# A change to a kernel

A Trainium2 kernel in raw Bass. Each change is traced through the code before it is run; then its result is given, and at the end why.

## The inputs

From the reference program:

~~~python
D_MODEL = 2048
BATCH = 1
SEQ = 256
DEPTH = 2
MEM_LEN = 256
MEM_HEADS = 4
MEM_HEAD_DIM = 128
MEM_WIDTH = MEM_HEADS * MEM_HEAD_DIM
MIX_WIDTH = D_MODEL - MEM_WIDTH
POOL_WINDOWS = (2, 4, 8, 16)
N_POOL_GROUPS = len(POOL_WINDOWS)
POOL_GROUP_DIM = MIX_WIDTH // N_POOL_GROUPS
DIFF_HEADS = 12
DIFF_QK_DIM = 64
DIFF_V_DIM = 2 * DIFF_QK_DIM
ROPE_DIM = DIFF_QK_DIM // 4
ROPE_THETA = 500000.0
Q_BLOCK = 128
D_FF = 5632
CONV_WIDTH = 3
LN_EPS = 1e-5
RMS_EPS = 1e-6
DEEPNORM_ALPHA = (2.0 * DEPTH) ** 0.25
DEEPNORM_BETA = (8.0 * DEPTH) ** -0.25
N_POOL_LAYERS = (DEPTH + 1) // 2
N_DIFF_LAYERS = DEPTH // 2
POOL_IN_WIDTH = MIX_WIDTH + MEM_WIDTH
DIFF_IN_WIDTH = 3 * MIX_WIDTH + MEM_WIDTH
kernel_name = 'hybrid_pool_diffattn_deepnorm'
~~~

The reference program's inputs, by name, type and shape:

~~~text
x: float32 [1, 256, 2048]
mem: float32 [1, 256, 2048]
positions: int32 [1, 256]
pool_w_in: float32 [1, 2048, 2048]
pool_w: float32 [1, 4, 384, 384]
pool_scale: float32 [1, 1536]
diff_w_in: float32 [1, 2048, 5120]
diff_lambda_q1: float32 [1, 64]
diff_lambda_k1: float32 [1, 64]
diff_lambda_q2: float32 [1, 64]
diff_lambda_k2: float32 [1, 64]
diff_subln_g: float32 [1, 128]
mem_w_kv: float32 [2, 2048, 1024]
w_out: float32 [2, 2048, 2048]
ln1_g: float32 [2, 2048]
ln1_b: float32 [2, 2048]
ffn_w_up: float32 [2, 2048, 11264]
ffn_conv_w: float32 [2, 3, 11264]
ffn_conv_b: float32 [2, 11264]
ffn_w_down: float32 [2, 5632, 2048]
ln2_g: float32 [2, 2048]
ln2_b: float32 [2, 2048]
~~~

## The kernel

This version passes the check below. Parts that the changes do not touch are left out, as marked.

~~~python
import math
from contextlib import ExitStack
import numpy as np
import concourse.bass as bass
from concourse import mybir
F32 = mybir.dt.float32
F32R = mybir.dt.float32r
I32 = mybir.dt.int32
ALU = mybir.AluOpType
ACT = mybir.ActivationFunctionType
AX = mybir.AxisListType
P = 128
DEPTH = 2
S = 256
# ... lines 15 to 32 left out
PIECE = 4
# ... lines 34 to 37 left out
FF_CHUNKS = D_FF // CHUNK
# ... lines 39 to 68 left out
POOL_ENDS = [[f(POOL_KT.index(kt) for kt in range(GROUP_T * g, GROUP_T * g + GROUP_T)) for f in (min, max)] for g in range(4)]
POOL_BANK = (3, 2, 7, 6, 5, 4)
QK_PAIRS = [(w, half) for w in DIFF_ORDER if w == 9 or w < 6 for half in range(2)]
QK_SLOT = [4 * DIFF_ORDER.index(w) + 5 + half for w, half in QK_PAIRS]
# ... lines 73 to 76 left out
SCORE_SLOT = [4 * DIFF_ORDER.index(3 + h // 4) + 7 + h % 4 for h in range(HEADS)]
# ... lines 78 to 91 left out
class Stream:
    def __init__(self, before, chunks, pieces, width=CHUNK, apart=0):
        self.chunks, self.pieces, self.width, self.apart = chunks, pieces, width, apart
        self.first = before.first + before.chunks * before.pieces if before else 0
        self.uses = [len(range(s, pieces, SLOTS)) for s in range(SLOTS)]
        self.loads = [before.loads[s] + before.chunks * before.uses[s] - (s < before.apart) if before else 0 for s in range(SLOTS)]
        self.half0 = (before.half0 + before.pieces) % HALVES if before else 0
        self.tail = pieces % SLOTS != 0 or (before is not None and before.pieces % SLOTS != 0)
    def granule(self, c, k, j):
        return c * (self.pieces * PIECE) + ((self.first + k) * PIECE + j)
# ... lines 102 to 104 left out
    def slot_split(self, c, k):
        back = 3 if self.tail and k < 3 else SLOTS
        return self.granule(c, k - back, PIECE)
    def split_at(self, k, j):
        return (self.half0 + k) % HALVES * PIECE + j
    def split_free(self, c, k, j):
        back = HALVES * PIECE
        if self.pieces % HALVES and k < HALVES and not (isinstance(c, int) and c == 0):
            back = PIECE if k == 0 else 3 * PIECE
        return self.granule(c, k, j) - back + 1
    def used(self, c):
        return self.granule(c, self.pieces, 0)
class Order:
    def __init__(self, eng, sem):
        self.eng, self.sem, self.count, self.steps = eng, sem, 0, 0
# ... lines 120 to 128 left out
def build(nc, a):
    ctx = ExitStack()
    def sb(name, shape, dt=F32, stack=ctx):
        return stack.enter_context(nc.sbuf_tensor(name, shape, dt))
    def sem(name):
        return ctx.enter_context(nc.semaphore(name))
    sb("split_margin", [P, SPLIT_MARGIN])
    raw = sb("raw", [P, SLOTS, PIECE * CHUNK])
# ... lines 137 to 142 left out
    def region(name, parts):
        stack = ExitStack()
        made = [sb(f"{name}_{n}", shape, dt, stack) for n, shape, dt in parts]
        stack.close()
        return made
# ... lines 148 to 161 left out
        ("kv", [P, 4, 512], F32), ("probs", [P, 2, TT, S], F32),
        ("scores", [P, TT, 2, S], F32), ("square", [P, 2 * TT, P], F32), ("rot", [P, 4, 128], F32)])
    held_split = [(f"w_{x}", [P, PIECE, CHUNK], F32R) for x in ("hi", "lo")]
    apart = ("apart", [P, APART], F32)
    pair_split = [(f"w_{x}", [P, 2, CHUNK], F32R) for x in ("hi", "lo")]
    _, _, _, _, up_hi2, up_lo2 = region("up_pair", [split_x, margin, ("act", [P, FF_T - 2 * PIECE - 5, 2, S], F32R), apart] + pair_split)
    _, _, _, _, _, _, _, kv_hi2, kv_lo2 = region("kv_head", [
        split_x, margin, ("kv", [P, 8, 512], F32), ("qmT", [P, MEM_HEADS, S], F32), ("moving_margin", [P, MOVING_MARGIN], F32),
        ("memT", [P, KT, 2, S], F32R), ("apart", [P, POOL_APART], F32)] + pair_split)
    head_split = [(f"w_{x}", [P, HEAD, CHUNK], F32R) for x in ("hi", "lo")]
    _, _, next_hi, next_lo, held_hi, held_lo, turned, rows = region("next", [split_x, margin] + head_split + [
        ("held_" + n, shape, dt) for n, shape, dt in held_split] + [("tokens", [P, TT, CHUNK], F32), ("rows", [P, 2, ROWS], F32)])
    _, _, _, next_raw = region("next_from", [split_x, margin, head_split[0], ("raw", [P, HEAD, CHUNK], F32)])
    out_gb, _, last_hi, last_lo = region("last", [("gb", [P, 2, D], F32), margin] + held_split)
    sb("regions", [P, (KT + FF_T) * 2 * S + STATIONARY_MARGIN])
    table = sb("table", [P, DEPTH, TABLE])
    ident = sb("ident", [P, P])
    mask = sb("mask", [P, 3, P])
    ident_r = sb("ident_r", [P, P], F32R)
    mask_r = sb("mask_r", [P, P], F32R)
    stats = sb("stats", [P, TT, 8, 6])
    mean_var = sb("mean_var", [P, TT, 2])
    rs1 = sb("rs1", [P, TT, 4])
    eps = sb("eps", [P, 2])
    rs_v = sb("rs_v", [P, TT, HEADS])
    rs_y = sb("rs_y", [P, TT, HEADS])
    rs_t = sb("rs_t", [P, TT, HEADS])
    rs_u = sb("rs_u", [P, TT, HEADS])
    mx = sb("mx", [P, 16])
    sums = sb("sums", [P, 16])
    recip = sb("recip", [P, HEADS, TT, 2])
    fold = sb("fold", [P, TT])
    lam_in = sb("lam_in", [P, 4, QK])
    lam = sb("lam", [P, 4])
    subln = sb("subln", [P, 1])
    steps16 = sb("steps16", [P, PAD], I32)
    pool_fix = sb("pool_fix", [P, len(WINDOWS), PAD])
    pos_i = sb("pos_i", [P, TT], I32)
    trig = sb("trig", [P, 7, TT, ROPE_HALF])
    acc = ctx.enter_context(nc.psum_tensor("acc", [P, 8, 512], F32))
    kv1_dram = nc.dram_tensor("kv1_dram", [P, 4, 512], F32, kind="Internal").ap()
    qmT = (qmT0, qmT1)
    normed_x = (xT, x_rows)
    probs = (probs0, probs1)
    kv = (kvbuf, kv1)
    def apart_at(st, c, k, j):
        return st in split_apart and isinstance(c, int) and (c, k, j // 2) == split_apart[st][2]
    def is_held(st, c, k):
# ... lines 210 to 215 stand in the diff
        return s_down0.granule(3, 4, 0) if st is s_diff else s_out[s_up.index(st)].used(0)
    def raw_place(st, c, k, j):
        if from_first(st, c):
            return first[:, PIECE * k + j, 0:CHUNK]
        if is_head(st, c, k):
            return next_raw[:, PIECE * k + j, :]
        return raw[:, k % SLOTS, j * CHUNK:j * CHUNK + st.width]
    def split_place(st, c, k, j):
        if is_head(st, c, k):
            return next_hi[:, PIECE * k + j, :], next_lo[:, PIECE * k + j, :]
        if is_held(st, c, k):
            hi, lo = (last_hi, last_lo) if st is s_down1 else (held_hi, held_lo)
            return hi[:, j, :], lo[:, j, :]
        if apart_at(st, c, k, j):
            hi, lo = split_apart[st][0:2]
            return hi[:, j % 2, :], lo[:, j % 2, :]
        at = st.split_at(k, j)
        return w_hi[:, at, 0:st.width], w_lo[:, at, 0:st.width]
    def bank(b, lo, hi):
        if isinstance(b, int):
            return acc[:, b, lo:hi]
        return acc[:, bass.ds(b, 1), lo:hi].rearrange("p a n -> p (a n)")
    def two(ap):
        return ap.rearrange("p (k s) -> p k s", k=2)
    def stage_place(b):
        return conv[:, b // 2 % 2, b % 2, :]
    s_kv = Stream(None, 4, 4, apart=SLOTS)
    s_pool_in = Stream(s_kv, 4, 4)
    s_pool_w = Stream(s_pool_in, 1, 3, MIX // 4)
    s_out0 = Stream(s_pool_w, 4, 4)
    s_up0 = Stream(s_out0, 2 * FF_CHUNKS, 4, apart=HEAD // PIECE)
    s_down0 = Stream(s_up0, 4, FF_T // PIECE)
    s_diff = Stream(s_down0, DIFF_W // CHUNK, 4, apart=HEAD // PIECE)
    s_out1 = Stream(s_diff, 4, 4)
    s_up1 = Stream(s_out1, 2 * FF_CHUNKS, 4, apart=HEAD // PIECE)
    s_down1 = Stream(s_up1, 4, FF_T // PIECE)
    split_apart = {s_kv: (kv_hi2, kv_lo2, (0, 0, 0)), s_pool_in: (pool_hi2, pool_lo2, (2, 2, 1)),
                   s_up0: (up_hi2, up_lo2, (1, 3, 1)), s_up1: (up_hi2, up_lo2, (1, 3, 1))}
    s_out, s_up, s_down = (s_out0, s_out1), (s_up0, s_up1), (s_down0, s_down1)
    normed_streams = (s_up0, s_diff, s_up1)
# ... lines 256 to 261 stand in the diff
    x_loaded, x_tok_loaded = [sem(f"x_loaded{i}") for i in range(4)], sem("x_tok_loaded")
    table_loaded, small_loaded = sem("table_loaded"), sem("small_loaded")
    zeroed, ident_made, steps_made, pads_made = sem("zeroed"), sem("ident_made"), sem("steps_made"), sem("pads_made")
    rounded, blank_made = sem("rounded"), sem("blank_made")
    pool_evacuated, pool_diffed, dT_hi, dT_made = sem("pool_evacuated"), sem("pool_diffed"), sem("dT_hi"), sem("dT_made")
    qm_evacuated = sem("qm_evacuated")
    kv_evacuated = sem("kv_evacuated")
    kv1_stored, kv1_loaded = sem("kv1_stored"), sem("kv1_loaded")
    dve_order = sem("dve_order")
    out_gb_loaded = sem("out_gb_loaded")
    stages = ["x", "mem", "ln1_0", "ln2_0", "ln1_1", "pool_mix", "diff_mix", "mem_o0", "mem_o1"]
    banked = {s: sem(f"{s}_banked") for s in stages}
    scaled = {s: sem(f"{s}_scaled") for s in stages}
    hi_split = {s: sem(f"{s}_hi_split") for s in stages}
    split = {s: sem(f"{s}_split") for s in stages}
    head_loaded = [sem(f"head_loaded{k}") for k in range(HEAD // PIECE)]
    rows_loaded, norm_made, rest_made = sem("rows_loaded"), sem("norm_made"), sem("rest_made")
    eps_made, var_made, root_made = sem("eps_made"), sem("var_made"), sem("root_made")
    up_copied, up_turned = sem("up_copied"), sem("up_turned")
    mem_scored = [sem(f"mem_scored{l}") for l in range(2)]
    mem_shifted = [sem(f"mem_shifted{l}") for l in range(2)]
    mem_exped = [sem(f"mem_exped{l}") for l in range(2)]
    mem_probs = [sem(f"mem_probs{l}") for l in range(2)]
    mem_pT = [sem(f"mem_pT{l}") for l in range(2)]
    mem_pT_copied = [sem(f"mem_pT_copied{l}") for l in range(2)]
    mem_o_made = [sem(f"mem_o_made{l}") for l in range(2)]
    mem_o_copied = [sem(f"mem_o_copied{l}") for l in range(2)]
    z_made = [[sem(f"z_made{l}{n}") for n in range(2)] for l in range(2)]
    tokens0_summed, tokens1_half = sem("tokens0_summed"), sem("tokens1_half")
    gb_loaded, gb_free = sem("gb_loaded"), sem("gb_free")
    tap_now = [[sem(f"tap_now{l}{s}") for s in range(2)] for l in range(2)]
    conv_made = [[sem(f"conv_made{l}{s}") for s in range(2)] for l in range(2)]
    silu_made = [sem(f"silu_made{l}") for l in range(2)]
    product_made = [sem(f"product_made{l}") for l in range(2)]
    act_hi = [sem(f"act_hi{l}") for l in range(2)]
    act_made = [sem(f"act_made{l}") for l in range(2)]
    h_evacuated = sem("h_evacuated")
    trig_arg, trig_made = sem("trig_arg"), sem("trig_made")
    lam_sum, lam_exp = sem("lam_sum"), sem("lam_exp")
    rotated, qk_banked, qk_copied = sem("rotated"), sem("qk_banked"), sem("qk_copied")
    scored, shifted, exped, mixed, masked = sem("scored"), sem("shifted"), sem("exped"), sem("mixed"), sem("masked")
    att_T, att_copied, o_made, squared = sem("att_T"), sem("att_copied"), sem("o_made"), sem("squared")
    o_normed = sem("o_normed")
    out_made, out_stored = sem("out_made"), sem("out_stored")
    scale_made, diag_made, out_centred, out_scaled, out_copied = (sem(x) for x in ("scale_made", "diag_made", "out_centred", "out_scaled", "out_copied"))
    block = ctx.enter_context(nc.Block())
    @block.sync
    def _(sp):
        def load_piece(st, c, k, w, col, piece=None):
            r = (k if piece is None else piece) * PIECE * P
            src = w[r:r + PIECE * P, bass.ds(col, st.width)].rearrange("(j p) n -> p j n", p=P)
            if is_head(st, c, k):
                sp.wait_ge(granule_used, head_free(st))
                sp.dma_start(next_raw[:, PIECE * k:PIECE * k + PIECE, :], src).then_inc(head_loaded[k], 16)
# ... lines 316 to 322 stand in the diff
            for k in range(st.pieces):
                load_piece(st, c, k, w, col, pieces[k] if pieces else None)
        def load_rows(l, n, n_ln, c):
            sp.wait_ge(gb_free, 2 * n_ln + 1 + c)
            for i, name in enumerate((f"ln{n + 1}_g", f"ln{n + 1}_b")):
                sp.dma_start(gb[:, i, :], a[name][l:l + 1, bass.ds(c * CHUNK + ROWS, CHUNK)].broadcast_to([P, CHUNK])).then_inc(gb_loaded, 16)
        def load_head_rows(l, n):
            sp.wait_ge(granule_used, s_down0.granule(3, 8, 0) if n == 1 else s_out[l].used(0))
            for i, name in enumerate((f"ln{n + 1}_g", f"ln{n + 1}_b")):
                sp.dma_start(rows[:, i, :], a[name][l:l + 1, 0:ROWS].broadcast_to([P, ROWS])).then_inc(rows_loaded, 16)
        for (lo, hi), loaded in zip(FIRST_PARTS, first_loaded):
            sp.dma_start(first[:, lo:hi, :], a["first"][:, lo:hi, :]).then_inc(loaded, 16)
        for k in range(4):
            load_piece(s_kv, 1, k, a["mem_w_kv"][0], CHUNK)
            sp.dma_start(x_raw[:, 4 * k:4 * k + 4, :], a["x_T"][:, 4 * k:4 * k + 4, :]).then_inc(x_loaded[k], 16)
        sp.dma_start(table[:, :, :], a["table"][:, :, :]).then_inc(table_loaded, 16)
        for i, name in enumerate(("diff_lambda_q1", "diff_lambda_q2", "diff_lambda_k1", "diff_lambda_k2")):
            sp.dma_start(lam_in[:, i, :], a[name][0:1, :].broadcast_to([P, QK])).then_inc(small_loaded, 16)
        sp.dma_start(subln[:, :], a["diff_subln_g"].rearrange("a p -> p a")).then_inc(small_loaded, 16)
        for t in range(TT):
            sp.dma_start(pos_i[:, t:t + 1], a["positions"][0:1, t * P:(t + 1) * P].rearrange("a p -> p a")).then_inc(small_loaded, 16)
        for c in range(2, 4):
            load_chunk(s_kv, c, a["mem_w_kv"][1], (c - 2) * CHUNK)
        sp.dma_start(x_tok[:, :, :], a["x"][0].rearrange("(t p) n -> p t n", p=P)).then_inc(x_tok_loaded, 16)
        for c in range(4):
            load_chunk(s_pool_in, c, a["pool_w_in"][0], POOL_ORDER[c] * CHUNK)
            if c == 1:
                sp.wait_ge(kv_evacuated, 4)
                sp.dma_start(kv1_dram[:, :, :], kvbuf[:, 4:8, :]).then_inc(kv1_stored, 16)
        load_chunk(s_pool_w, 0, a["pool_w"][0].rearrange("g r n -> (g r) n"), 0, POOL_W_PIECES)
        for l in range(DEPTH):
            if l == 1:
                for c in range(DIFF_W // CHUNK):
                    for k in range(4):
                        load_piece(s_diff, c, k, a["diff_w_in"][0], DIFF_ORDER[c] * CHUNK, OUT_PIECES[1][k] if c == DIFF_LAST else None)
                        if (c, k) == (0, 1):
                            load_head_rows(0, 1)
                        if k == 3 and 0 < c < 3:
                            load_rows(0, 1, 1, c - 1)
                    if c == 0:
                        sp.wait_ge(kv1_stored, 16)
                        sp.wait_ge(granule_used, s_down[0].used(3))
                        sp.dma_start(kv1[:, :, :], kv1_dram[:, :, :]).then_inc(kv1_loaded, 16)
            for c in range(4):
                load_chunk(s_out[l], c, a["w_out"][l], c * CHUNK, OUT_PIECES[1 if c == 3 else l])
            def load_pair(g):
                load_chunk(s_up[l], 2 * g, a["ffn_w_up"][l], g * CHUNK)
                load_chunk(s_up[l], 2 * g + 1, a["ffn_w_up"][l], g * CHUNK + D_FF)
            for k in range(4):
                load_piece(s_up[l], 0, k, a["ffn_w_up"][l], 0)
                if k == 1:
                    load_head_rows(l, 0)
            load_chunk(s_up[l], 1, a["ffn_w_up"][l], D_FF)
            load_rows(l, 0, 2 * l, 0)
            load_pair(1)
            load_rows(l, 0, 2 * l, 1)
            with nc.sync.Fori(2, FF_CHUNKS) as g:
                load_pair(g)
            load_chunk(s_down[l], 0, a["ffn_w_down"][l], 0)
            if l == 1:
                sp.wait_ge(granule_used, s_up[1].used(2 * FF_CHUNKS - 1))
                for i, name in enumerate(("ln2_g", "ln2_b")):
                    sp.dma_start(out_gb[:, i, :], a[name][1:2, :].broadcast_to([P, D])).then_inc(out_gb_loaded, 16)
            with nc.sync.Fori(1, 4) as c:
                load_chunk(s_down[l], c, a["ffn_w_down"][l], c * CHUNK)
        out_rows = a["out"][0].rearrange("(t p) n -> p t n", p=P)
        made = [0, 0]
        for t, cols, by in OUT_PARTS:
            made[by] += 1
            sp.wait_ge((out_made, out_copied)[by], made[by])
            sp.dma_start(out_rows[:, t, cols], x_tok[:, t, cols]).then_inc(out_stored, 16)
        sp.wait_ge(out_stored, 16 * (len(OUT_PARTS) + 1))
    @block.gpsimd
    def _(pool):
        nc.gpsimd.memset(ident[:, :], 0.0).then_inc(zeroed, 1)
        nc.gpsimd.memset(mask[:, :, :], 0.0).then_inc(zeroed, 1)
        pool.wait_ge(zeroed, 2)
        nc.gpsimd.affine_select(out=ident[:, :], in_=ident[:, :], compare_op=ALU.not_equal, fill=1.0,
                                base=0, pattern=[[-1, P]], channel_multiplier=1).then_inc(ident_made, 1)
        for t in (0, 2):
            ins = nc.gpsimd.affine_select(out=mask[:, t, :], in_=mask[:, t, :], compare_op=ALU.is_ge, fill=MASKED,
                                          base=0, pattern=[[-1, P]], channel_multiplier=1)
        ins.then_inc(ident_made, 1)
        nc.gpsimd.iota(steps16[:, :], pattern=[[1, PAD]], base=1, channel_multiplier=0).then_inc(steps_made, 1)
# ... lines 407 to 412 stand in the diff
            if j == 0 and is_head(st, c, k):
                act_e.wait_ge(head_loaded[k], 16 * (normed_streams.index(st) + 1))
            elif j == 0 and not from_first(st, c):
                act_e.wait_ge(piece_loaded[k % SLOTS], st.loaded(c, k))
            hi, _ = split_place(st, c, k, j)
            free = st.split_free(c, k, j)
            if st in normed_streams and isinstance(c, int) and c == 0:
                free = head_free(st) if is_head(st, c, k) else st.granule(0, 0, 0)
            if st in s_up and apart_at(st, c, k, j):
                free = s_out[s_up.index(st)].used(0)
            if is_held(st, c, k):
                free = st.used(0) if st in s_out else s_down0.granule(3, 6, 0) if st is s_down0 else s_up1.used(2 * FF_CHUNKS - 1)
            if not (isinstance(free, int) and free <= 0):
                act_e.wait_ge(granule_used, free)
            nc.scalar.activation(hi, raw_place(st, c, k, j), ACT.Copy).then_inc(hi_made, 1)
        def hi_piece(st, c, k):
            for j in range(PIECE):
                hi_granule(st, c, k, j)
        def split_hi(stage, b, dst, kt0, src, before=0):
            if src == "staged":
                act_e.wait_ge(scaled[stage], b + 1 - before)
                src = stage_place(b)
            else:
                act_e.wait_ge(banked[stage], b + 1)
            nc.scalar.activation(dst[:, kt0:kt0 + 2, 0, :], two(src), ACT.Copy).then_inc(hi_split[stage], 1)
        def root_table():
            act_e.wait_ge(eps_made, 1)
            nc.scalar.activation(eps[:, 1:2], eps[:, 0:1], ACT.Sqrt)
        def root(n_ln, t):
            act_e.wait_ge(var_made, 2 * n_ln + 1 + t)
            nc.scalar.activation(rs1[:, t, 3:4], mean_var[:, t, 1:2], ACT.Sqrt, bias=eps[:, 0:1]).then_inc(root_made, 1)
        def first_chunk(st, l, n):
            stage, n_ln, x = f"ln{n + 1}_{l}", 2 * l + n, normed_x[n]
            def hi_of(t, kt0, kts, b, made):
                act_e.wait_ge(banked[stage], made)
                nc.scalar.activation(x[:, kt0:kt0 + kts, 0, t * P:(t + 1) * P], acc[:, b, 0:kts * P].rearrange("p (k s) -> p k s", k=kts),
                                     ACT.Copy).then_inc(hi_split[stage], 1)
            def rest(t):
                act_e.wait_ge(norm_made, 2 * n_ln + 1 + t)
                nc.scalar.activation(x_tok[:, t, ROWS:D], x_tok[:, t, ROWS:D], ACT.Identity,
                                     bias=rs1[:, t, 2:3], scale=rs1[:, t, 1:2]).then_inc(rest_made, 1)
            def split_bank(b):
                act_e.wait_ge(banked[stage], b + 2)
                for f in range(2):
                    gain = LN_COL + 2 * n * KT + 2 * b + f
                    ins = nc.scalar.activation(stage_place(b)[:, f * S:(f + 1) * S], acc[:, b, f * S:(f + 1) * S], ACT.Identity,
                                               bias=table[:, l, gain + KT:gain + KT + 1], scale=table[:, l, gain:gain + 1])
                ins.then_inc(scaled[stage], 1)
                split_hi(stage, b, x, 2 * b, "staged", before=4)
# ... lines 462 to 512 left out
        def taps(l, s, g):
            act_e.wait_ge(granule_used, s_up[l].used(2 * g + s))
            if s == 1:
                act_e.wait_ge(lo_made, s_up[l].granule(2 * g + 1, 0, 0) + 1)
            elif not isinstance(g, int):
# ... lines 518 to 534 left out
        def kv_out(c):
            act_e.wait_ge(granule_used, s_kv.used(c))
# ... lines 537 to 546 left out
        for n in range(16):
            c, k = n // 4, n % 4
            for j in range(PIECE):
                i = PIECE * n + j
                if i == 0:
                    hi, raw_w = split_place(s_kv, 0, 0, 0)[0], raw_place(s_kv, 0, 0, 0)
                    act_e.wait_ge(first_loaded[0], 16)
                    nc.scalar.activation(hi[:, 0:HALF], raw_w[:, 0:HALF], ACT.Copy).then_inc(half_hi, 1)
                    nc.scalar.activation(hi[:, HALF:], raw_w[:, HALF:], ACT.Copy).then_inc(hi_made, 1)
                else:
                    if any(lo == i for lo, _ in FIRST_PARTS):
                        mem_hi([lo for lo, _ in FIRST_PARTS].index(i))
# ... lines 559 to 571 left out
        def pool_out(c):
            act_e.wait_ge(granule_used, s_pool_in.used(c))
# ... lines 574 to 582 left out
        for n in range(16):
            c, k = n // 4, n % 4
            for j in range(PIECE):
                hi_granule(s_pool_in, c, k, j)
                mem_beside(0, n, j, MEM_SLOT[0])
                if (k, j) == (0, 3):
                    if c == 0:
                        kv_out(3)
                    elif c == 1:
                        act_e.wait_ge(granule_used, s_pool_in.used(0))
# ... lines 593 to 611 left out
        for l in range(DEPTH):
# ... lines 613 to 619 left out
            else:
                def h_out(c):
                    act_e.wait_ge(granule_used, s_diff.used(c))
# ... lines 623 to 693 left out
            with nc.scalar.Fori(1, 3) as c:
# ... lines 695 to 707 left out
            def ffn_up(g):
                hi_piece(s_up[l], 2 * g + 1, 0)
                if isinstance(g, int):
                    act_e.wait_ge(granule_used, s_up[l].used(0))
# ... lines 712 to 715 left out
                silu(l, 0, g)
                silu(l, 1, g)
                hi_piece(s_up[l], 2 * g + 1, 3)
            first_chunk(s_up[l], l, 0)
            ffn_up(0)
            with nc.scalar.Fori(1, FF_CHUNKS) as g:
                ffn_gate(g)
                ffn_up(g)
            last = FF_CHUNKS - 1
            hi_piece(s_down[l], 0, 0)
            taps(l, 1, last)
            hi_piece(s_down[l], 0, 1)
            for b in range(2):
                for j in range(PIECE):
                    hi_granule(s_down[l], 0, 2 + b, j)
                    if j == 1:
                        act_hi_part(l, b, last)
            for k in range(4, FF_T // PIECE):
                hi_piece(s_down[l], 0, k)
            with nc.scalar.Fori(1, 3) as c:
                for k in range(FF_T // PIECE):
                    hi_piece(s_down[l], c, k)
            for k in range(FF_T // PIECE):
                hi_piece(s_down[l], 3, k)
        def diagonal(t):
            act_e.wait_ge(scale_made, 2 * (2 * DEPTH - 1) + 1 + t)
            nc.scalar.activation(conv[:, 0, t, 0:P], ident[:, :], ACT.Copy, scale=rs1[:, t, 1:2]).then_inc(diag_made, 1)
        def out_copy(n, t, cs):
            act_e.wait_ge(out_scaled, n + 1)
            nc.scalar.activation(x_tok[:, t, cs], acc[:, n, :], ACT.Copy).then_inc(out_copied, 1)
        root_table()
        root(2 * DEPTH - 1, 0)
        diagonal(0)
        root(2 * DEPTH - 1, 1)
        out_copy(0, 0, QUARTER[3])
        diagonal(1)
        for q in range(2):
            out_copy(1 + q, 1, QUARTER[1 + q])
        act_e.wait_ge(out_copied, 3)
        nc.scalar.dma_start(a["out"][0, P:2 * P, QUARTER[2]], x_tok[:, 1, QUARTER[2]]).then_inc(out_stored, 16)
    @block.vector
    def _(dve):
        order = Order(dve, dve_order)
        def loop(start, end, per, body):
            before, steps = order.count, order.steps
            with nc.vector.Fori(start, end) as i:
                order.count = before + (i - start) * per
                body(i)
# ... lines 764 to 772 stand in the diff
        def scale_bank(stage, b, src, gain, bias=None, filled=None):
            if filled is not None:
                dve.wait_ge(granule_used, filled)
            else:
                dve.wait_ge(banked[stage], b + 1)
            if b >= 4:
                dve.wait_ge(split[stage], b - 3)
            for f in range(2):
                args = (bias(f), ALU.mult, ALU.add) if bias else (1.0, ALU.mult, ALU.mult)
                ins = nc.vector.tensor_scalar(stage_place(b)[:, f * S:(f + 1) * S], src[:, f * S:(f + 1) * S], gain(f), *args)
            ins.then_inc(scaled[stage], 1)
        def split_lo(stage, b, dst, kt0, src, after=0):
            dve.wait_ge(hi_split[stage], b + 1 + after)
            nc.vector.tensor_tensor(dst[:, kt0:kt0 + 2, 1, :], two(src), dst[:, kt0:kt0 + 2, 0, :].bitcast(F32),
                                    ALU.subtract).then_inc(split[stage], 1)
        def rsqrt(of):
            v, y, t, u = of(rs_v), of(rs_y), of(rs_t), of(rs_u)
            order.done(nc.vector.tensor_scalar(y.bitcast(I32), v.bitcast(I32), -0.5, RSQRT_MAGIC, ALU.mult, ALU.add))
            order.done(nc.vector.tensor_tensor(t, y, y, ALU.mult))
            order.done(nc.vector.scalar_tensor_tensor(t, t, -RSQRT_STEP, v, ALU.mult, ALU.mult))
            order.done(nc.vector.scalar_tensor_tensor(y, t, RSQRT_STEP * RSQRT_CENTRE, y, ALU.add, ALU.mult))
            order.done(nc.vector.tensor_tensor(t, y, y, ALU.mult))
            order.done(nc.vector.tensor_tensor(t, t, v, ALU.mult))
            order.done(nc.vector.tensor_scalar(u, t, 0.375, -1.25, ALU.mult, ALU.add))
            order.done(nc.vector.tensor_tensor(u, u, t, ALU.mult))
            order.done(nc.vector.scalar_tensor_tensor(y, u, 1.875, y, ALU.add, ALU.mult))
        def resid_out(st, c):
            dve.wait_ge(granule_used, st.used(c))
            for t in range(TT):
                cols = x_tok[:, t, bass.ds(c * CHUNK, CHUNK)]
                order.then(nc.vector.scalar_tensor_tensor(cols, cols, ALPHA, bank(2 * c + t, 0, CHUNK), ALU.mult, ALU.add))
            order.wait()
            def row(t, at):
                return stats[:, t, bass.ds(at, 1), :].rearrange("p a n -> p (a n)")
            order.then(nc.vector.bn_stats(row(0, c), x_tok[:, 0, bass.ds(c * CHUNK, CHUNK)]))
            for half in range(2):
                order.then(nc.vector.bn_stats(row(1, c * 2 + half), x_tok[:, 1, bass.ds(c * CHUNK + half * HALF, HALF)]))
        def proj_chunk(st, c):
            lo_piece(st, c, 0)
            resid_out(st, c - 1)
            for k in range(1, st.pieces):
                lo_piece(st, c, k)
        def last_proj_chunk(st):
            lo_piece(st, 3, 0)
            for j in range(PIECE - 1):
                lo_granule(st, 3, 1, j)
            resid_out(st, 2)
            lo_granule(st, 3, 1, PIECE - 1)
            for k in range(2, st.pieces):
# ... lines 822 to 828 left out
        def resid_tokens1(st, half, n_ln):
            if half == 0:
                dve.wait_ge(tokens1_half, n_ln + 1)
            else:
                dve.wait_ge(granule_used, st.used(3))
# ... lines 834 to 854 left out
        def norm_chunk(l, n, st, nxt):
            stage, n_ln, x = f"ln{n + 1}_{l}", 2 * l + n, normed_x[n]
            def centred_rows(t, lo, hi):
                cols = x_tok[:, t, lo:hi]
                order.then(nc.vector.scalar_tensor_tensor(cols, cols, mean_var[:, t, 0:1], rows[:, 0, lo:hi], ALU.subtract, ALU.mult))
# ... lines 860 to 868 left out
            def lo_of(t, kt0, kts, b, made):
                dve.wait_ge(hi_split[stage], made)
                ts = slice(t * P, (t + 1) * P)
                nc.vector.tensor_tensor(x[:, kt0:kt0 + kts, 1, ts], acc[:, b, 0:kts * P].rearrange("p (k s) -> p k s", k=kts),
                                        x[:, kt0:kt0 + kts, 0, ts].bitcast(F32), ALU.subtract).then_inc(split[stage], 1)
# ... lines 874 to 933 left out
        def mem_o_lo(l, b):
            dve.wait_ge(hi_split[f"mem_o{l}"], b + 1)
            kts = slice(MIX_T + 2 * b, MIX_T + 2 * b + 2)
            nc.vector.tensor_tensor(x_rows[:, kts, 1, :], qmT[l][:, 2 * b:2 * b + 2, :], x_rows[:, kts, 0, :].bitcast(F32),
                                    ALU.subtract).then_inc(split[f"mem_o{l}"], 1)
# ... lines 939 to 955 left out
        def act_lo_part(l, b, g):
            dve.wait_ge(act_hi[l], g * 2 + (b + 1))
            kts = bass.ds(g * 4 + 2 * b, 2)
            nc.vector.tensor_tensor(act[:, kts, 1, :], two(conv[:, 1, b, :]), act[:, kts, 0, :].bitcast(F32),
                                    ALU.subtract).then_inc(act_made[l], 1)
# ... lines 961 to 979 left out
        def reduce_angles(turns):
# ... lines 981 to 984 left out
            order.done(nc.vector.tensor_scalar(turn, turn, whole, None, ALU.subtract))
# ... lines 986 to 999 left out
        def mem_lo(part):
# ... lines 1001 to 1005 left out
            nc.vector.tensor_tensor(memT[:, lo:hi, 1, :], first[:, lo:hi, CHUNK:CHUNK + S], memT[:, lo:hi, 0, :].bitcast(F32),
                                    ALU.subtract).then_inc(split["mem"], 1)
        def x_lo(b):
            dve.wait_ge(hi_split["x"], b + 1)
            kts = slice(2 * b, 2 * b + 2)
            nc.vector.tensor_tensor(xT[:, kts, 1, :], x_raw[:, kts, :], xT[:, kts, 0, :].bitcast(F32), ALU.subtract).then_inc(split["x"], 1)
        for n in range(16):
            c, k = n // 4, n % 4
            for j in range(PIECE):
# ... lines 1015 to 1017 left out
                if any(lo == i for lo, _ in FIRST_PARTS):
                    mem_lo([lo for lo, _ in FIRST_PARTS].index(i))
# ... lines 1020 to 1035 left out
        def lambda_value():
            dve.wait_ge(lam_exp, 1)
            order.done(nc.vector.tensor_tensor(lam[:, 0:1], lam[:, 3:4], lam[:, 2:3], ALU.subtract))
            order.done(nc.vector.tensor_scalar(lam[:, 0:1], lam[:, 0:1], -LAM_INIT, None, ALU.add))
            order.then(nc.vector.tensor_scalar(subln[:, :], subln[:, :], 1.0 - LAM_INIT, None, ALU.mult))
        def pool_step(f, n, g, i):
# ... lines 1042 to 1052 left out
            if i == doublings + 1:
                ins = nc.vector.scalar_tensor_tensor(pool_h[:, fs, PAD:PAD + S], src[:, fs, PAD:PAD + S], 1.0 / WINDOWS[g],
                                                     pool_h[:, fs, PAD:PAD + S], ALU.mult, ALU.subtract)
# ... lines 1056 to 1072 left out
        def dT_lo_part(c):
# ... lines 1074 to 1076 left out
            nc.vector.tensor_tensor(dT[:, kt:kt + 4, 1, :], pool_h[:, :, PAD:PAD + S],
                                    dT[:, kt:kt + 4, 0, :].bitcast(F32), ALU.subtract).then_inc(dT_made, 1)
# ... lines 1079 to 1109 left out
        for l in range(DEPTH):
            if l == 0:
                def pool_scale(i):
                    kt = MIX_T - 2 - 2 * i
                    scale_bank("pool_mix", i, acc[:, POOL_BANK[kt // 2], :], lambda f: table[:, 0, SCALE_COL + kt + f:SCALE_COL + kt + f + 1],
                               filled=s_pool_w.granule(0, 0, 1) + max(POOL_ENDS[(kt + f) // GROUP_T][1] for f in range(2)))
# ... lines 1116 to 1126 left out
            else:
                def rotate(c):
# ... lines 1129 to 1144 left out
                    order.then(nc.vector.tensor_tensor(x1, tmp[0], tmp[1], ALU.subtract))
# ... lines 1146 to 1177 left out
                def beside(n, j):
# ... lines 1179 to 1197 left out
                    if (n, j) in NORM_AT:
                        norm_heads(4 * NORM_AT.index((n, j)))
                norm_chunk(0, 1, s_down[0], s_diff)
# ... lines 1201 to 1249 left out
            lo_piece(s_down[l], 0, 0)
            conv_bank(l, 1, 0, last)
            lo_piece(s_down[l], 0, 1)
            conv_bank(l, 1, 1, last)
            product(l, 0, last)
            lo_piece(s_down[l], 0, 2)
            product(l, 1, last)
            act_lo_part(l, 0, last)
            lo_piece(s_down[l], 0, 3)
            act_lo_part(l, 1, last)
            for k in range(4, FF_T // PIECE):
                lo_piece(s_down[l], 0, k)
            dve.wait_ge(gb_free, 4 * l + 2 + 1)
            loop(1, 3, 5, lambda c: proj_chunk(s_down[l], c))
            last_proj_chunk(s_down[l])
        def centred(t, cs):
            cols = x_tok[:, t, cs]
            nc.vector.scalar_tensor_tensor(cols, cols, mean_var[:, t, 0:1], out_gb[:, 0, cs], ALU.subtract, ALU.mult).then_inc(out_centred, 1)
        def scaled_out(t, cs, centred_parts):
            cols = x_tok[:, t, cs]
            dve.wait_ge(out_centred, centred_parts)
            nc.vector.scalar_tensor_tensor(cols, cols, rs1[:, t, 1:2], out_gb[:, 1, cs], ALU.mult, ALU.add).then_inc(out_made, 1)
        last_ln = 2 * DEPTH - 1
        resid_tokens0(last_ln)
        dve.wait_ge(out_gb_loaded, 32)
        norm_rsqrt(last_ln, 0)
        centred(0, slice(0, 2 * CHUNK))
        centred(0, slice(2 * CHUNK, D))
        scaled_out(0, slice(0, 2 * CHUNK), 1)
        scaled_out(0, QUARTER[2], 2)
        resid_tokens1(s_down[1], 0, last_ln)
        resid_tokens1(s_down[1], 1, last_ln)
        norm_rsqrt(last_ln, 1, beside=lambda: centred(1, QUARTER[0]))
        centred(1, QUARTER[1])
        scaled_out(1, QUARTER[0], 3)
        for q in (2, 3):
            centred(1, QUARTER[q])
        scaled_out(1, QUARTER[3], 6)
    @block.tensor
    def _(pe):
        def product3(out, w, x, start, stop):
            pe.matmul(out, w[0], x[0], start=start, stop=False, skip_group_check=True)
            pe.matmul(out, w[0], x[1], start=False, stop=False, skip_group_check=True)
            return pe.matmul(out, w[1], x[0], start=False, stop=stop, skip_group_check=True)
        def features_granule(st, c, k, j, src, bank0):
            kt = PIECE * k + j
            hi, lo = split_place(st, c, k, j)
            pe.wait_ge(lo_made, st.granule(c, k, j) + 1)
            for f in range(4):
                fs = slice(f * P, (f + 1) * P)
                ins = product3(bank(bank0 + f // 2, (f % 2) * S, (f % 2 + 1) * S), (hi[:, fs], lo[:, fs]),
                               (src[:, kt, 0, :], src[:, kt, 1, :]), kt == 0 and f % 2 == 0, kt == KT - 1)
            ins.then_inc(granule_used, 1)
# ... lines 1303 to 1309 stand in the diff
                               (hi, lo), (k, j) == (0, 0), (k, j) == (st.pieces - 1, PIECE - 1))
            ins.then_inc(granule_used, 1)
        def features_chunk(st, c, src, bank0):
            for k in range(st.pieces):
                for j in range(PIECE):
                    features_granule(st, c, k, j, src, bank0)
        def tokens_chunk(st, c, src, bank0, pieces=None, ready=None):
            for k in range(st.pieces):
                for j in range(PIECE):
                    if ready is not None and j % 2 == 0:
                        pe.wait_ge(ready, 2 * k + j // 2 + 1)
                    tokens_granule(st, c, k, j, src, bank0, pieces[k] if pieces else None)
        def last_tokens_chunk(st, src, pieces=None, ready=None, norm=None):
            c, first = 3, st.pieces - HELD
            def last_product(t, k, j, cols=slice(0, CHUNK), to=None, first=(0, 0)):
                kt, ts = PIECE * (pieces[k] if pieces else k) + j, slice(t * P, (t + 1) * P)
                hi, lo = split_place(st, c, k, j)
                out = acc[:, LAST_BANK[t] if to is None else to, 0:cols.stop - cols.start]
                return product3(out, (src[:, kt, 0, ts], src[:, kt, 1, ts]), (hi[:, cols], lo[:, cols]),
                                (k, j) == first, (k, j) == (st.pieces - 1, PIECE - 1))
            for k in range(first):
                for j in range(PIECE):
                    if ready is not None and j % 2 == 0:
                        pe.wait_ge(ready, 2 * k + j // 2 + 1)
                    pe.wait_ge(lo_made, st.granule(c, k, j) + 1)
                    last_product(0, k, j)
                    last_product(1, k, j).then_inc(granule_used, 1)
            granules = [(k, j) for k in range(first, st.pieces) for j in range(PIECE)]
            for k, j in granules:
                pe.wait_ge(lo_made, st.granule(c, k, j) + 1)
                ins = last_product(0, k, j)
            ins.then_inc(tokens0_summed, 1)
            def first_quad(q):
                l, n = norm
                pe.wait_ge(z_made[l][n], 1 + q)
                transpose_kts(0, QUAD_BANK[0][q], PIECE * q, PIECE).then_inc(banked[f"ln{n + 1}_{l}"], 1)
            for i, (k, j) in enumerate(granules[:-3]):
                last_product(1, k, j).then_inc(granule_used, 1)
            if norm:
                first_quad(0)
                first_quad(1)
            for k, j in granules[-3:]:
                ins = last_product(1, k, j, slice(0, HALF))
            ins.then_inc(tokens1_half, 1)
            for k, j in granules[-3:]:
                last_product(1, k, j, slice(HALF, CHUNK), LAST_BANK[2], granules[-3]).then_inc(granule_used, 1)
        def transpose_kts(t, b, kt0, kts):
            for f in range(kts):
# ... lines 1358 to 1364 left out
        def normed_chunk(st, l, n):
            stage, z, x = f"ln{n + 1}_{l}", z_made[l][n], normed_x[n]
            def product(i, t):
                hi, lo = split_place(st, 0, i // PIECE, i % PIECE)
                ts = slice(t * P, (t + 1) * P)
                pe.wait_ge(lo_made, st.granule(0, 0, i) + 1)
                return product3(acc[:, t, :], (x[:, i, 0, ts], x[:, i, 1, ts]), (hi, lo), i == 0, i == KT - 1)
            def transposed(t, b, kt0, kts, made):
                pe.wait_ge(z, made)
# ... lines 1374 to 1381 left out
            for i in range(HEAD):
# ... lines 1383 to 1390 left out
                product(i, 1).then_inc(granule_used, 1)
            for i in range(HEAD, KT):
# ... lines 1393 to 1398 left out
                product(i, 1).then_inc(granule_used, 1)
# ... lines 1400 to 1436 left out
        def early_granule(i):
            hi, lo = split_place(s_kv, 0, i // PIECE, i % PIECE)
# ... lines 1439 to 1441 left out
            if i == 0:
                pe.wait_ge(head_rounded, 1)
                pe.wait_ge(half_hi, 1)
                for f in range(4):
                    if f == 2:
                        pe.wait_ge(hi_made, 1)
# ... lines 1448 to 1451 left out
            else:
                pe.wait_ge(split["mem"], i + 1)
                pe.wait_ge(hi_made, i + 1)
# ... lines 1455 to 1457 left out
            pe.wait_ge(lo_made, i + 1)
            for f in range(4):
                ins = product(f, lo, 0)
            ins.then_inc(granule_used, 1)
# ... lines 1462 to 1464 left out
        for n in range(16):
# ... lines 1466 to 1468 left out
            for j in range(PIECE):
                i = PIECE * n + j
                if i >= SINGLES and any(lo == i for lo, _ in FIRST_PARTS):
                    pe.wait_ge(split["mem"], [lo for lo, _ in FIRST_PARTS].index(i) + 1)
# ... lines 1473 to 1493 left out
        for k in range(3):
# ... lines 1495 to 1497 left out
            for j in range(PIECE):
                kt = PIECE * POOL_W_PIECES[k] + j
                g = kt // GROUP_T
                hi, lo = split_place(s_pool_w, 0, k, j)
                pe.wait_ge(lo_made, s_pool_w.granule(0, k, j) + 1)
# ... lines 1503 to 1510 left out
                ins.then_inc(granule_used, 1)
        for l in range(DEPTH):
# ... lines 1513 to 1521 left out
            else:
# ... lines 1523 to 1537 left out
                def beside(n, j):
                    mem_beside(1, n, j, MEM_SLOT[1])
                    for h in range(HEADS):
                        if (n, j) == (SCORE_SLOT[h], 0):
                            pe.wait_ge(qk_copied, QK_PAIRS.index((3 + h // 4, h % 4 // 2)) + 1)
# ... lines 1543 to 1576 left out
                    for h in range(HEADS):
# ... lines 1578 to 1584 left out
                        if (n, j) == VALUE_AT[h]:
                            if h % 4 == 0:
                                pe.wait_ge(h_evacuated, DIFF_ORDER.index(6 + h // 4) + 1)
                            if h == 0:
                                pe.wait_ge(qk_copied, QK_PAIRS.index((1, 1)) + 1)
# ... lines 1590 to 1620 left out
            with nc.tensor.Fori(1, 3) as c:
# ... lines 1622 to 1635 left out
            with nc.tensor.Fori(1, FF_CHUNKS) as g:
# ... lines 1637 to 1640 left out
            with nc.tensor.Fori(0, 3) as c:
                tokens_chunk(s_down[l], c, act, c * 2, ready=act_made[l])
            last_tokens_chunk(s_down[l], act, norm=(0, 1) if l == 0 else None)
# ... lines 1644 to 1671 left out
    laid_out.update(x_T=x_T, first=np.concatenate([first_keys, mem_T], axis=2))
# ... lines 1673 to 1680 left out
~~~

## The check

Each version is built for the chip and then run in the instruction-level simulator with its race detector on. The run must end, and the outputs must be finite and agree with the reference within bounds. A version can fail by a data race, a semaphore race, a deadlock, NaN or inf, wrong values, a read of memory that it has not written, or a refusal by the build. The simulator fills memory that was never written with NaN and refuses most reads of bytes that still belong to an earlier tile. The race detector takes semaphore waits and drains, with what follows from them, as order. Queue order serves between TensorE's matmuls and transposes, except in the row-tile case below; on another engine it does not order a compute instruction's write after an earlier compute instruction's read, whatever the distance. It also counts as data races, when nothing orders them, two engines on one PSUM bank and 32-partition quadrant, reads included; two matmuls from different row tiles of one tiling mode into one bank and quadrant; and two Pool instructions in which different Q7 cores both read or both write the same 16 partitions, the cores being counted from each operand's start partition. A wait on an engine's compute instruction covers its earlier compute instructions. Most reads of SBUF or PSUM bytes last written under another tensor's name are refused, padding included.

## Change 1, to the kernel above

~~~diff
--- before.py
+++ after.py
@@ -210,6 +210,10 @@
         return st in s_out + s_down and isinstance(c, int) and (c, k) == (3, st.pieces - 1)
     def from_first(st, c):
         return st is s_kv and c == 0
+    def by_pool(st, c, j):
+        return st in s_down and j == PIECE - 1 and not (isinstance(c, int) and c == 3)
+    def pool_lo_count(st, c, k):
+        return c * st.pieces + (s_down.index(st) * 3 * st.pieces + k + 1)
     def is_head(st, c, k):
         return st in normed_streams and isinstance(c, int) and c == 0 and k < HEAD // PIECE
     def head_free(st):
@@ -256,6 +260,7 @@
     piece_loaded = [sem(f"piece_loaded{s}") for s in range(SLOTS)]
     hi_made = sem("hi_made")
     lo_made = sem("lo_made")
+    pool_lo_made = sem("pool_lo_made")
     granule_used = sem("granule_used")
     first_loaded = [sem(f"first_loaded{i}") for i in range(len(FIRST_PARTS))]
     head_rounded, half_hi = sem("head_rounded"), sem("half_hi")
@@ -316,7 +321,7 @@
                 return
             free = st.slot_split(c, k)
             if not (isinstance(free, int) and free <= 0) and not (st is s_kv and c == 1):
-                sp.wait_ge(lo_made, free)
+                sp.wait_ge(granule_used if st in s_down and not isinstance(c, int) else lo_made, free)
             dst = raw[:, k % SLOTS, :].rearrange("p (j n) -> p j n", n=CHUNK)[:, :, 0:st.width]
             sp.dma_start(dst, src).then_inc(piece_loaded[k % SLOTS], 16)
         def load_chunk(st, c, w, col, pieces=None):
@@ -407,6 +412,12 @@
         nc.gpsimd.memset(gb[:, :, :], 0.0).then_inc(gb_free, 1)
         pool.wait_ge(granule_used, s_kv.used(3))
         nc.gpsimd.memset(pool_h[:, :, 0:PAD], 0.0).then_inc(pads_made, 1)
+        for st in s_down:
+            with nc.gpsimd.Fori(0, 3) as c:
+                for k in range(st.pieces):
+                    pool.wait_ge(hi_made, st.granule(c, k, PIECE - 1) + 1)
+                    hi, lo = split_place(st, c, k, PIECE - 1)
+                    nc.gpsimd.tensor_tensor(lo, raw_place(st, c, k, PIECE - 1), hi.bitcast(F32), ALU.subtract).then_inc(pool_lo_made, 1)
     @block.scalar
     def _(act_e):
         def hi_granule(st, c, k, j):
@@ -764,9 +775,12 @@
                 assert order.steps - steps == per, (order.steps - steps, per)
             order.count = before + (end - start) * per
         def lo_granule(st, c, k, j):
+            if by_pool(st, c, j):
+                return
             dve.wait_ge(hi_made, st.granule(c, k, j) + 1)
             hi, lo = split_place(st, c, k, j)
-            nc.vector.tensor_tensor(lo, raw_place(st, c, k, j), hi.bitcast(F32), ALU.subtract).then_inc(lo_made, 1)
+            made = 2 if j == PIECE - 2 and by_pool(st, c, PIECE - 1) else 1
+            nc.vector.tensor_tensor(lo, raw_place(st, c, k, j), hi.bitcast(F32), ALU.subtract).then_inc(lo_made, made)
         def lo_piece(st, c, k):
             for j in range(PIECE):
                 lo_granule(st, c, k, j)
@@ -1303,7 +1317,10 @@
         def tokens_granule(st, c, k, j, src, bank0, piece=None):
             kt = PIECE * (k if piece is None else piece) + j
             hi, lo = split_place(st, c, k, j)
-            pe.wait_ge(lo_made, st.granule(c, k, j) + 1)
+            if by_pool(st, c, j):
+                pe.wait_ge(pool_lo_made, pool_lo_count(st, c, k))
+            else:
+                pe.wait_ge(lo_made, st.granule(c, k, j) + 1)
             for t in range(TT):
                 ts = slice(t * P, (t + 1) * P)
                 ins = product3(bank(bank0 + t, 0, CHUNK), (src[:, kt, 0, ts], src[:, kt, 1, ts]),
~~~

### Trace

1. The diff, in order.
 - Helpers: `by_pool(st, c, j)` is true for s_down0/s_down1, j = 3, any chunk except an integer 3. `pool_lo_count` gives `c*pieces + index*3*pieces + k + 1`.
 - New semaphore `pool_lo_made`.
 - `load_piece`: the wait before refilling `raw` becomes `granule_used` for s_down with a loop-register chunk. It stays `lo_made` in every other case.
 - Pool: after the pads memset, for both down streams and chunks 0..2, one subtraction per piece. It reads `raw` and `w_hi`, writes `w_lo`, and increments `pool_lo_made`.
 - DVE `lo_granule`: returns at j = 3 for those chunks, and j = 2 increments `lo_made` by 2.
 - PE `tokens_granule`: waits on `pool_lo_made` at j = 3 for those chunks.

2. Stream numbers. D_FF is 5632, so FF_T = 44 and a down stream has 44/4 = 11 pieces. `back = 3 if self.tail and k < 3 else SLOTS` fits 11 % SLOTS = 3. With `s_kv` using `apart=SLOTS` for its four `first` pieces, SLOTS = 4. The constant's own line is left out, but the deduction is tight. Write G for `s_down0.granule(0,0,0)`. Piece k of chunk 0 then covers granules G+4k .. G+4k+3.

3. Count of `pool_lo_made`. Stream 0, chunk 0, k = 0 expects 1. Chunk 0, k = 10 expects 11, chunk 1, k = 0 expects 12, and chunk 2, k = 10 expects 33. Stream 1 begins at 1·3·11 + 0 + 1 = 34. Pool issues exactly 11 increments per chunk in that order, so each PE wait names its own increment. Only Pool increments this semaphore, and nothing clears it.

4. Count of `lo_made`. DVE in chunk 0, piece 0 gives j0 → G+1, j1 → G+2, j2 → G+4, and no j3. Piece 1 starts at G+4, so the totals per piece are kept. In chunk 3 `by_pool(st, 3, ...)` is false, because DVE passes the integer 3, and increments of 1 return. PE's `last_tokens_chunk` waits on `lo_made` with DVE doing all four, which agrees. What changes is the meaning: G+4 now says j2 is subtracted, and nothing about j3.

5. Operands of the Pool instruction. `raw`, `w_hi` and `w_lo` are all SBUF, and Pool is barred only from PSUM. The dtypes are those the DVE instruction used. Pool's partition mapping is lane-for-lane here, since all operands start at partition 0. Within a chunk, consecutive Pool subtractions touch different granules, and they read nothing a different core wrote. No refusal shows.

6. Is Pool's write to `w_lo` ordered after PE's last read of that place? `pool.wait_ge(hi_made, granule+1)` follows ACT's `hi_granule`, which itself does `act_e.wait_ge(granule_used, free)` for the same split position. PE's read of both halves precedes that `granule_used`. Hence Pool's write follows PE through ACT. The place is also the same on both sides: `split_at` depends on k and j only, and `is_held` needs an integer 3, which Pool never passes.

7. Who may overwrite the `raw` bytes Pool reads? First the register chunks. For c = 1, k = 4, SP waits `granule_used >= granule(1,0,4)`. PE reaches that only after its j3 wait on `pool_lo_made`, which follows Pool's read of slot 0 j3. For c = 1, k = 0, back is 3, so the wait is for chunk 0 piece 8 to be used, which is slot 0 again. Closed by the `granule_used` branch.

8. Now the integer chunk. SP runs `load_chunk(s_down[l], 0, a["ffn_w_down"][l], 0)`, so c is the integer 0, and `not isinstance(c, int)` is false. The wait stays on `lo_made`. At k = 4 `free = slot_split(0,4) = granule(0, 0, 4) = G+4`, destination slot 4 % 4 = 0. By step 4, `lo_made` reaches G+4 at DVE's j2 of piece 0.
 Pool's subtraction for piece 0 j3 reads `raw[:, 0, 3*CHUNK:4*CHUNK]`, and the DMA writes the whole of `raw[:, 0, :]`.
 Does anything order them? DVE's j2 waits for `hi_made >= G+3` only, and DVE never waits on `pool_lo_made`. SP's other waits before this point concern earlier pieces and earlier streams. PE's wait on Pool leads to `granule_used`, which SP does not wait for here.

9. The same wait also lost ACT's read. ACT's `hi_granule(s_down[0], 0, 0, 3)` reads `raw` slot 0 j3 and makes `hi_made` G+4. Previously DVE's j3 waited for that before its increment. Now `lo_made` = G+4 needs only `hi_made` = G+3. So the refill is unordered against both ACT's rounding of j3 and Pool's subtraction of it. This repeats for k = 5..10: k = 10 waits for granule(0,6,4) and writes slot 2, where piece 6 j3 may still be read.

10. Could the later `piece_loaded` or `hi_made` chain close it afterwards? Those order reads after loads. The overwrite needs the reads before the DMA's issue, and the only issue condition is the DVE increment. A DMA issued by SP takes no order from Pool or ACT queues; the Trainium skill's DMA page leaves ordering to semaphore waits made before issue.

11. Remaining places. Could the `granule_used` wait in chunk 3 deadlock with PE's held pieces? SP's k = 10 waits for piece 6 used. PE increments `granule_used` per granule for pieces below `11 - HELD`. HELD is not printed, but `load_head_rows` waits for `s_down0.granule(3, 8, 0)`, which suggests HELD = 3, so piece 6 is counted early. The first s_diff loads into `raw` wait on `lo_made` for chunk 3 granules, all made by DVE.

12. Weighing. The missing order in steps 8 and 9 exists on every schedule, since no chain joins the two accesses, and it comes in layer 0, chunk 0, piece 4, before any chunk 3 concern. Wrong values could follow if the DMA landed early, but the race detector should report the unordered DMA write against the ACT or Pool read of `raw` first. The forecast is a data race.

Verdict before the run: it fails with a data race (chance of passing: 4 in 100).

### Result

The version failed with a data race.

~~~text
RaceCondition: Single-core race (core 0)
WRITE(raw) without proper synchronization with prior op READ(raw) which is Activation instruction #767, but this WRITE is only synchronized with Activation instructions through #766. The current op is SDMA packets on HWDGE queue of SP (qSPDynamicHW) engines 0,1,2,3,4,5,6,7,8,9,10,11,12,13,14,15 (#170 on engine 0).
Prior Instruction I-1935 : ACT Activation wait:S[granule_used]>=552 out=[dt.float32r@w_hi_set+3584:[[4096, 128], [1, 512]]] in=[dt.float32@raw_set+1536:[[8192, 128], [1, 512]], 0, 1, 0] func=ActivationFunctionType.Copy  update:S[hi_made]++1
Current Instruction I-297 :  SP DMACopy wait:S[lo_made]>=560 out=[dt.float32@raw_set:[[8192, 128], [512, 4], [1, 512]]] in=[dt.float32@in_ffn_w_down_set+4194304:[[2048, 128], [262144, 4], [1, 512]]] queue=qSPDynamicHW mode=Copy oob_is_err=True cce_op=AluOpType.bypass single_packet=False ant_dge_precooked=True  update:S[piece_loaded0]+=16
~~~

## Trying a fix

Steps 8 and 9 found it: with G = 556, the SP copy's `lo_made`>=560 is G+4, its source offset 4194304 is row 2048 (piece 4), and Activation #767 reads slot 0's j3 at raw+1536. Chunk 0's refills need `granule_used`.

~~~diff
--- before.py
+++ after.py
@@ -322,5 +322,5 @@
             free = st.slot_split(c, k)
             if not (isinstance(free, int) and free <= 0) and not (st is s_kv and c == 1):
-                sp.wait_ge(granule_used if st in s_down and not isinstance(c, int) else lo_made, free)
+                sp.wait_ge(granule_used if st in s_down and not (isinstance(c, int) and k < SLOTS) else lo_made, free)
             dst = raw[:, k % SLOTS, :].rearrange("p (j n) -> p j n", n=CHUNK)[:, :, 0:st.width]
             sp.dma_start(dst, src).then_inc(piece_loaded[k % SLOTS], 16)
~~~

Chunk 0's refills from k = 4 now wait for PE, whose j3 products follow Pool's subtraction and, through `hi_made`, ACT's rounding. Pieces 0 to 3 replace s_up data, which DVE alone subtracts, so `lo_made` still serves there. A deadlock looks unlikely: PE can use each piece before the one four later is loaded. Left-out lines and the Pool loop's untested later chunks remain the risk. Chance of passing: 87 in 100.

The patched version passed the check.

The run confirms that the patched version passes, the Pool loop's later chunks included; it was not run on a chip. The patch cures the fault: PE's count stands behind both reads of `raw`. It gives up an overlap, since chunk 0's refills from k = 4 now wait for PE's products and not merely for the subtractions. Pool's subtractions all stay. No other printed place needs mending.

## Why change 1 failed

The rule that decides the case is in the message and the code: a DMA write into `raw` must be ordered after each earlier read of those bytes, and the wait before its issue covers only what comes before the counted increment. The Trainium skill's DMA page also leaves order to semaphore waits made before issue, so a chip could overwrite weights still being read; that damage was not run.

Before the change, DVE's own j = 3 step waited for ACT's rounding and did the subtraction itself before it raised `lo_made`, so that count covered both reads.

The trace in hindsight. Steps 8 and 9 decided it, and they hold. Step 2's SLOTS = 4 was deduced from printed lines, since the constant's own line is left out; the message's row of 8192 elements, 4 × 2048, confirms it. Step 11's HELD = 3 remains a guess, but the patched version keeps the chunk 3 wait on `granule_used`, so its deadlock doubt is closed in the simulator.

To carry over. When part of one engine's work moves to another and the old counter keeps its totals, check every wait on that counter for the reads and writes it no longer covers.
